# A change to a kernel

A Trainium2 kernel in raw Bass. Each change is traced through the code before it is run; then its result is given, and at the end why.

## The inputs

From the reference program:

~~~python
D_MODEL = 1024
BATCH = 1
SEQ = 256
DEPTH = 1
MLA_HEADS = 8
MLA_NOPE = 64
MLA_ROPE = 32
MLA_V = 64
MLA_QK = MLA_NOPE + MLA_ROPE
MLA_Q_RANK = 256
MLA_KV_RANK = 128
RET_HEADS = 4
RET_DK = 64
RET_DV = 128
CHUNK = 128
Q_BLOCK = 128
D_FF = 4 * D_MODEL
ROPE_BASE = 10000.0
EPS = 1e-5
MLA_WIDTH = MLA_HEADS * MLA_V
RET_WIDTH = RET_HEADS * RET_DV
MIX_WIDTH = MLA_WIDTH + RET_WIDTH
ALPHA = (2.0 * DEPTH) ** 0.25
BETA = (8.0 * DEPTH) ** -0.25
IN_SPLITS = (MLA_Q_RANK, MLA_KV_RANK, MLA_ROPE,
             RET_HEADS * RET_DK, RET_HEADS * RET_DK, RET_WIDTH, RET_WIDTH)
IN_WIDTH = sum(IN_SPLITS)
IN_OFFSETS = tuple(int(v) for v in np.cumsum(IN_SPLITS)[:-1])
N_META = 16
DN_HEADS = 4
DN_HEAD_DIM = 128
DN_WIDTH = DN_HEADS * DN_HEAD_DIM
DN_CONV = 4
DN_CHUNK = 64
SB_HEADS = 8
SB_HEAD_DIM = 64
SB_WIDTH = SB_HEADS * SB_HEAD_DIM
SB_BLOCK = 128
N_BRANCH = 2
IN_COLS = 4 * DN_WIDTH + 2 * DN_HEADS + 3 * SB_WIDTH + N_BRANCH * D_MODEL
COL_DN_V0 = 2 * DN_WIDTH
def setup_inputs(seed=0):
    out = dict(first_inputs(seed))
    for name, value in second_inputs(seed + 1).items():
        if name != "x":
            out[name + "_2"] = value
    return out
def setup_inputs(seed=0):
    import zlib
    import numpy as np
    out = dict(_drawn_inputs(seed))
    spreads = {}
    factors = {'b_ada': 5.507,
     'mla_q_norm': 8.0,
     'w_uq': 5.159,
     'mla_kv_norm': 8.0,
     'ret_gn_g': 8.0,
     'ret_gn_b': 33.669,
     'ln2_b': 2.765,
     'meta_tokens_2': 4.302,
     'b_gate_2': 8.0,
     'dn_a_log_2': 4.862,
     'dn_norm_g_2': 8.0,
     'ln1_b_2': 2.687,
     'router_group_b_2': 28.537,
     'router_expert_b_2': 32.023,
     'ln2_b_2': 2.852}
    for name, (base, spread) in spreads.items():
        noise = np.random.default_rng([zlib.crc32(name.encode()), seed]).standard_normal(out[name].shape)
        drawn = base * np.exp(spread * noise) if base else spread * noise
        out[name] = __import__('jax').numpy.asarray(drawn.astype(out[name].dtype))
    for name, factor in factors.items():
        out[name] = (out[name] * factor).astype(out[name].dtype)
    return out
~~~

## The kernel

This version passes the check below. Parts that the changes do not touch are left out, as marked.

~~~python
from collections import namedtuple
from contextlib import ExitStack
import numpy as np
import concourse.bass as bass
from concourse import mybir
ALU = mybir.AluOpType
ACT = mybir.ActivationFunctionType
AX = mybir.AxisListType.X
F32 = mybir.dt.float32
I32 = mybir.dt.int32
P = 128
DM = 1024
KD = DM // P
T = 2
NT = T * P
# ... lines 16 to 18 left out
QR, KVR, ROPE = 256, 128, 32
MH, NOPE, MV = 8, 64, 64
QK = NOPE + ROPE
RH, RDK, RDV = 4, 64, 128
# ... lines 23 to 28 left out
DH, DD = 4, 128
# ... lines 30 to 137 left out
def build(nc, IN, out):
    ctx = ExitStack()
    with ctx:
        def sb(name, shape, dt=F32):
            return ctx.enter_context(nc.sbuf_tensor(name, shape, dt))
        names = """
# ... lines 144 to 152 left out
            mod_ev flag sel xg xgv sct yv yh idx hrow xr0 landed9 perm entries
            """.split()
        S = namedtuple("Semaphores", names)(*[ctx.enter_context(nc.semaphore("s_" + n)) for n in names])
        landed = [S.landed0, S.landed1, S.landed2, S.landed3, S.landed4, S.landed5, S.landed6, S.landed7,
                  S.landed8, S.landed9]
        psum = ctx.enter_context(nc.psum_tensor("psum", [P, 8, 512], F32))
# ... lines 159 to 162 left out
        gnB = sb("gnB", [P, 2, RH * RDV])
        X = sb("X", [P, T, DM])
        hT = sb("hT", [P, KD, L2])
        small = sb("small", [P, 336])
        modc = sb("modc", [P, 48])
        SCR = 19456
        scr = sb("scr", [P, SCR])
        def C(name, a=0, b=None):
            o, k = CONST[name]
            return cst[:, o + a:o + (k if b is None else b)]
        def V(name, a=0, b=None):
            o, k = COLS[name]
            return col[:, o + a:o + (k if b is None else b)]
        def arena(off, *shape):
            n = int(np.prod(shape))
            assert off + n <= SCR, (off, n)
            a = scr[:, off:off + n]
            if len(shape) == 2:
                return a.rearrange("p (a b) -> p a b", b=shape[1])
            if len(shape) == 3:
                return a.rearrange("p (a b c) -> p a b c", b=shape[1], c=shape[2])
            return a
# ... lines 185 to 189 left out
        epsc = small[:, 40:41]
# ... lines 191 to 196 left out
        nmax = small[:, 80:96]
# ... lines 198 to 200 left out
        gmv = small[:, 176:192].rearrange("p (n s) -> p n s", s=2)
        grs = small[:, 192:200]
        gsd = small[:, 200:208]
# ... lines 204 to 208 left out
        rg = arena(2880, T, 512)
        qnat = arena(3904, T * 9, QK)
        qnat4 = scr[:, 3904:3904 + T * 9 * QK].rearrange("p (t h d) -> p t h d", t=T, d=QK)
        qT = arena(5632, MH, NT)
        kT = arena(7680, MH, NT)
        vN = arena(9728, T, 512)
        mixT = arena(10752, KD, NT)
        Sb = arena(12800, MH, NT)
        S0 = arena(14848, MH, P)
        PT = scr[:, 15872:15872 + 3072].rearrange("p (k h q) -> p k h q", k=3, h=MH)
        qcn = arena(12800, T, 384)
        qnT = arena(13568, 2, NT)
        kvnT = arena(14080, NT)
        wuq = arena(15872, 2, 768)
        wukv = arena(17408, 1024)
        trig = arena(18944, 4, 64)
        cosT = trig[:, 0, :].rearrange("p (t f) -> p t f", t=T)
# ... lines 226 to 236 stand in the diff
        TK = scr[:, 7680:15872].rearrange("p (j n w) -> p j n w", j=8, n=2)
        TWK = [[arena(5120, 512), arena(17664, 512)], [arena(18176, 512), arena(18688, 512)]]
        SK3 = arena(15872, 8, P)
        SK = scr[:, 16896:17664].rearrange("p (j n q) -> p j n q", j=2, n=3)
        p1s, u2s, vs, u3s, ysum = (arena(n, 512) for n in (4096, 4608, 17664, 18176, 18688))
        metaX = scr[0:META, 11776:11776 + DM]
        cB = arena(5632, DM)
        junk = arena(6656, DM)
# ... lines 245 to 275 left out
        b_ = lambda n: psum[:, n, :]
# ... lines 277 to 287 left out
        def rotary(eng, link, x, heads, half, step, tmp_a, tmp_b):
            x1, x2 = x[:, :, :, 0:half], x[:, :, :, half:2 * half]
            for t in range(T):
                cb = cosT[:, t:t + 1, 0:32:step].broadcast_to([P, heads, half])
                sb_ = sinT[:, t:t + 1, 0:32:step].broadcast_to([P, heads, half])
                a = tmp_a[:, 0:heads * half].rearrange("p (h d) -> p h d", d=half)
                b = tmp_a[:, heads * half:2 * heads * half].rearrange("p (h d) -> p h d", d=half)
                c = tmp_b[:, 0:heads * half].rearrange("p (h d) -> p h d", d=half)
                d = tmp_b[:, heads * half:2 * heads * half].rearrange("p (h d) -> p h d", d=half)
# ... lines 297 to 300 left out
                eng.tensor_tensor(x1[:, t], a, b, ALU.subtract)
# ... lines 302 to 691 left out
        def act_second(act, link, ln_sqrt, act_hT):
            sc = nc.scalar
            act.wait_ge(S.g2_mm, 1)
            sc.copy(sbv[:, 0, :], b_(6)).then_inc(S.g2_ev, 1)
# ... lines 696 to 700 left out
            sc.activation(t2, t4, ACT.Exp, scale=-1.0).then_inc(S.ex01, 1)
# ... lines 702 to 713 left out
            def norm_roots(first):
                for i in range(first, first + 4):
                    act.wait_ge(S.nsq, i + 1)
                    q = i < 4
                    sc.activation(nrm[:, i, :], psum[:, 4 + i % 4, 0:L2], ACT.Sqrt, bias=epsq if q else epsk,
                                  scale=float(DD) if q else 1.0).then_inc(S.nr, 1)
# ... lines 720 to 740 left out
            sc.activation(kdN, kdN, ACT.Exp).then_inc(S.ex01, 1)
# ... lines 742 to 754 left out
            sc.copy(M2[0:META, 1024:1088], psum[0:META, 5, 0:64]).then_inc(S.rd_a, 1)
# ... lines 756 to 765 left out
            sc.copy(M3[:, 0:1024], psum[:, 3:5, :].rearrange("p a b -> p (a b)")).then_inc(S.rd_a, 1)
# ... lines 767 to 769 left out
            def log_keep(g):
# ... lines 771 to 775 left out
                for j in range(5):
                    x = lk[4 * g + j] if j < 4 else lkm[g]
                    sc.activation(x, x, ACT.Ln, bias=1.0).then_inc(S.zl, 1)
            def weights(g):
                act.wait_ge(S.za, 5 * g + 1)
                sc.activation(lkm[g], psum[:, 4, 0:NT], ACT.Exp).then_inc(S.zw, 1)
                for j in range(4):
                    act.wait_ge(S.zk, 4 * g + j + 1)
                    sc.activation(lk[4 * g + j], zk_at(4 * g + j), ACT.Exp).then_inc(S.zw, 1)
            log_keep(0)
            act.wait_ge(S.os, 1)
            sc.activation(orn, oss, ACT.Sqrt, bias=epsk, scale=1.0 / DD).then_inc(S.os, 1)
# ... lines 788 to 798 left out
        def dve_second(dve, v, link, chain, residual, normalise, to_hT, proj_wait):
# ... lines 800 to 851 left out
                last = v.tensor_tensor_reduce(prob(M3, p), bank_prob(4, p, 6)[r], C("ident")[r, 0:(META if t == 2 else P)],
                                              1.0, 0.0, ALU.mult, ALU.add, dN[r, t, h:h + 1])
# ... lines 854 to 868 left out
            v.tensor_tensor(kdN[0:META, 2, :], psum[0:META, 6, META - 1:64:META], dN[0:META, 2, :],
                            ALU.subtract).then_inc(S.E01, 1)
# ... lines 871 to 882 left out
            for t in range(3):
                r = slice(0, META) if t == 2 else slice(0, P)
                n = META if t == 2 else P
                src = psum[r, t, :].rearrange("p (h d) -> p h d", d=P)
# ... lines 887 to 911 left out
            v.tensor_tensor(x8(M6), two(0), mask8("ident"), ALU.add)
            v.tensor_tensor(m4(M6), mt4(2), mask4("ident"), ALU.add).then_inc(S.rd_v, 1)
# ... lines 914 to 927 left out
            v.scalar_tensor_tensor(x8(M4), two(0), -1.0, mask8("ident"), ALU.mult, ALU.add).then_inc(S.rd_v, 1)
# ... lines 929 to 952 left out
            def mask(g, j):
# ... lines 954 to 962 left out
            for i in range(4):
# ... lines 964 to 967 left out
                v.tensor_tensor(M4[r, f], M1[r, f], psum[r, 0, :], ALU.subtract).then_inc(S.vn_v, 1)
# ... lines 969 to 1303 left out
                last = nc.tensor.transpose(psum[0:NE, 5, t * P:(t + 1) * P], comb[:, t, :], C("ident"))
# ... lines 1305 to 1349 left out
        def act_experts(act, link, ln_sqrt):
            act.wait_ge(S.rt_x, 1)
            nc.scalar.activation(gex[:, :, :], gex[:, :, :], ACT.Exp)
            nc.scalar.activation(ed[:, :, :], dl[:, :, :], ACT.Exp).then_inc(S.ex01, 1)
# ... lines 1354 to 1361 left out
        def gains_out(act, q):
            act.wait_ge(S.gains, q + 1)
            nc.scalar.copy(last_row[q], b_(3)).then_inc(S.gains_v, 1)
# ... lines 1365 to 1367 left out
        def act_gathered(act):
            def gathered(p):
                act.wait_ge(S.xg, p + 1)
                nc.scalar.copy(xg[p % 2][:, 0:4, :].rearrange("p k n -> p (k n)"), b_(0)).then_inc(S.xgv, 1)
# ... lines 1372 to 1390 left out
        def act_dense(act):
            act.wait_ge(S.hrow, 32)
            for s, e in enumerate(TURNS):
# ... lines 1394 to 1396 left out
                nc.scalar.copy(combB[:, e % 2, :], psum[:, 2 * (e % 2), 0:NT]).then_inc(S.cB_ev, 1)
# ... lines 1398 to 1401 left out
        def dve_experts(dve, v, link, chain, residual, normalise):
# ... lines 1403 to 1442 left out
            v.tensor_reduce(dl, m2.rearrange("p (t g) o -> p t (g o)", t=T), AX, ALU.add).then_inc(S.rt_x, 1)
# ... lines 1444 to 1457 left out
            v.tensor_scalar(rank_diag, C("ident")[0:RANKED, 0:RANKED], rank_col, None, ALU.mult).then_inc(S.cmb, 1)
# ... lines 1459 to 1464 left out
            v.tensor_scalar(alpha_i, C("ident"), ALPHA, None, ALU.mult)
# ... lines 1466 to 1494 left out
            def mean_and_gain(t):
                link(half_stats(t, 1))
                v.bn_aggr(mv[:, t, :], stat[:, t, :, :].rearrange("p n s -> p (n s)")).then_inc(S.ln_v, 1)
                dve.wait_ge(S.ln_v, ln_count(6, t))
# ... lines 1499 to 1504 left out
            def scale_and_shift(t):
                dve.wait_ge(S.ln_s, ln_count(6, t))
# ... lines 1507 to 1696 left out
        def _(sp):
            sp.dma_start(X[:, :, :], IN["x"].rearrange("(t p) d -> p t d", p=P)).then_inc(S.in_x, 16)
            sp.dma_start(C("ident"), IN["consts"][:, 0:P]).then_inc(S.in_cst, 16)
# ... lines 1700 to 1769 left out
            for n in range(2 * T):
                t, f = n // 2, slice(n % 2 * 512, (n % 2 + 1) * 512)
# ... lines 1772 to 1775 left out
        def _(pool):
            chain = [0]
            def link(ins):
                chain[0] += 1
                ins.then_inc(S.pool, 1)
                pool.wait_ge(S.pool, chain[0])
            def rows(i, buf, sem):
                pool.dma_start(rowB[:, buf, :, :], IN["rows"][i].partition_broadcast(P)).then_inc(sem, 16)
# ... lines 1784 to 1786 left out
            def affine(i, count):
                buf = i % 2
                pool.wait_ge((S.in_row0, S.in_row1)[buf], 16 * (i // 2 + 1))
                pool.wait_ge(S.xn_tr, tr_count(count, 1))
                g = rowB[:, buf, 0:1, :].broadcast_to([P, T, DM])
                b = rowB[:, buf, 1:2, :].broadcast_to([P, T, DM])
# ... lines 1793 to 1795 left out
            pool.dma_start(wuq[:, :, :], IN["w_uq"]).then_inc(S.in_mla, 16)
            pool.dma_start(wukv[:, :], IN["w_ukv"]).then_inc(S.in_mla, 16)
            pool.dma_start(gnB[:, :, :], IN["gn"].partition_broadcast(P)).then_inc(S.in_mla, 16)
# ... lines 1799 to 1802 left out
            rotary(nc.gpsimd, link, rqk[:, :, :].rearrange("p t (h d) -> p t h d", d=64), 8, 32, 1,
                   scr[:, 14848:15360], scr[:, 15360:15872]).then_inc(S.ret, 1)
            pool.wait_ge(S.ret, 1)
            nc.gpsimd.tensor_tensor(rkz[:, :, :], rqk[:, 0, 256:512].rearrange("p (h d) -> p h d", d=64),
                                    C("zeta").unsqueeze(2).broadcast_to([P, RH, RDK]), ALU.mult).then_inc(S.ret, 1)
            pool.wait_ge(S.rqkT, 2)
            nc.gpsimd.tensor_tensor(rqx[:, :, :], rqT[:, 0:2, P:NT], C("xi").rearrange("p (a b) -> p a b", a=2),
                                    ALU.mult).then_inc(S.ret, 1)
            pool.dma_start(wba[:, :, :], IN["w_ba"]).then_inc(S.in_dn, 16)
# ... lines 1812 to 1828 stand in the diff
            for f in range(FT):
                pool.wait_ge(S.ff_rl, f + 1)
                if f >= 16:
                    pool.wait_ge(S.y2_mm, (f - 16) // 2 + 1)
                nc.gpsimd.tensor_tensor(fTr[:, f % 16, :], frl[:, f % 4, :], frl[:, f % 4, :], ALU.mult)\
                    .then_inc(S.ff_sq, 1)
            affine(3, 3)
            pool_tail(pool, link, affine, rows)
        @block.tensor
        def _(pe):
            mm = nc.tensor.matmul
            def keep_warm(bank, count, width=512):
                for _ in range(count):
                    mm(psum[:, bank, 0:width], C("ident"), C("neg").broadcast_to([P, width]),
                       start=True, stop=True)
            def transposes(i, first=0, end=T):
                for t in range(first, end):
# ... lines 1846 to 1851 left out
                    for k in range(KD):
                        last = nc.tensor.transpose(psum[:, 2 * t + k // 4, (k % 4) * P:(k % 4 + 1) * P],
                                                   X[:, t, k * P:(k + 1) * P], C("ident"))
                    last.then_inc(S.xn_tr, 1)
            def out_proj(name, src, norm, pairs):
                for half in range(2):
                    landed_wait(pe, AT[name] + half)
                for t in range(T):
                    for half in range(2):
# ... lines 1861 to 1863 left out
                        for k in range(KD):
                            if t == 0 and half == 0 and k % 2 == 0:
                                pe.wait_ge(pairs, k // 2 + 1)
                            last = mm(b_(4 + 2 * t + half), src[:, k, t * P:(t + 1) * P], w[:, k, :],
# ... lines 1868 to 1880 left out
            for half in range(2):
                last = mm(b_(4 + half), C("ident")[0:1, 0:1].broadcast_to([1, P]), crow[:, half * 512:(half + 1) * 512],
# ... lines 1883 to 1910 left out
            pe.wait_ge(S.ret, 1)
            pe.wait_ge(S.pj_ev_a, 1)
            pe.wait_ge(S.pj_ev_v, 1)
            for a in range(4):
                for t in range(T):
                    last = nc.tensor.transpose(psum[:, 2 + a // 2, (a % 2) * NT + t * P:(a % 2) * NT + (t + 1) * P],
                                               rqk[:, t, a * P:(a + 1) * P], C("ident"))
            last.then_inc(S.rqk_tr, 1)
            pe.wait_ge(S.qn, 1)
            for a in range(3):
                for t in range(T):
                    last = nc.tensor.transpose(psum[:, a // 2, (a % 2) * NT + t * P:(a % 2) * NT + (t + 1) * P],
                                               qcn[:, t, a * P:(a + 1) * P], C("ident"))
# ... lines 1924 to 1926 left out
            for k in range(KD):
                last = nc.tensor.transpose(psum[:, 5, k * META:(k + 1) * META], metaX[:, k * P:(k + 1) * P],
                                           C("ident")[0:META, 0:META])
            last.then_inc(S.rqk_tr, 1)
            pe.wait_ge(S.rqkT, 2)
            for t in range(T):
                for h in range(RH):
                    r = slice(64 * (h % 2), 64 * (h % 2) + 64)
# ... lines 1935 to 1938 left out
            pe.wait_ge(S.ret, 2)
            pe.wait_ge(S.pj_ev_v, 3)
            for h in range(RH):
                r = slice(64 * (h % 2), 64 * (h % 2) + 64)
# ... lines 1943 to 1945 left out
            pe.wait_ge(S.qnT, 1)
            pe.wait_ge(S.in_mla, 48)
            for i, (t, half) in enumerate(((0, 0), (0, 1), (1, 0), (1, 1))):
                if i == 2:
                    pe.wait_ge(S.meta_h, 1)
                if i == 3:
                    pe.wait_ge(S.pj_ev_v, 4)
                for k in range(2):
# ... lines 1954 to 1971 stand in the diff
            for par in range(2):
                r = slice(64 * par, 64 * par + 64)
                for t in range(T):
                    for a in range(2):
                        h = 2 * a + par
                        o = psum[:, 2 + par, (2 * t + a) * P:(2 * t + a + 1) * P]
                        last = mm(o, rsT[:, 4 * par + 2 * t + a, :], rv[:, t, h * P:(h + 1) * P],
                                  start=True, stop=(t == 0))
# ... lines 1980 to 1999 stand in the diff
            for part in range(2):
                for h in range(4 * part, 4 * part + 4):
                    last = mm(psum[:, 4 + h // 2, (h % 2) * NT:(h % 2 + 1) * NT], qT[0:QK, h, P:NT], kT[0:QK, h, :],
                              start=True, stop=True)
                last.then_inc(S.sc, 1)
            pe.wait_ge(S.mod_ev, 1)
            for h in range(MH):
                last = mm(psum[:, h // 4, (h % 4) * P:(h % 4 + 1) * P], qT[0:QK, h, 0:P], kT[0:QK, h, 0:P],
                          start=True, stop=True)
            last.then_inc(S.sc, 1)
            pe.wait_ge(S.ro_n, 1)
            ada(5)
            ada(6)
            pe.wait_ge(S.mod_ev, 2)
            ada(7)
            for part in range(2):
                pe.wait_ge(S.sm, part + 1)
                for k in range(2):
                    for h in range(4 * part, 4 * part + 4):
                        last = nc.tensor.transpose(psum[:, 4 + 2 * k + part, (h % 4) * P:(h % 4 + 1) * P],
                                                   Sb[:, h, k * P:(k + 1) * P], C("ident"))
            last.then_inc(S.p_tr, 1)
            pe.wait_ge(S.mod_ev, 3)
            ada(8)
            pe.wait_ge(S.sm, 3)
            for h in range(MH):
                last = nc.tensor.transpose(psum[:, h // 4, (h % 4) * P:(h % 4 + 1) * P], S0[:, h, :], C("ident"))
            last.then_inc(S.p_tr, 1)
            pe.wait_ge(S.gated, 1)
            pe.wait_ge(S.mod_ev, 5)
            for a in range(4):
                for t in range(T):
                    last = nc.tensor.transpose(psum[:, 2 + a // 2, (a % 2) * NT + t * P:(a % 2) * NT + (t + 1) * P],
                                               ro[:, t, a * P:(a + 1) * P], C("ident"))
            last.then_inc(S.rg_mm, 1)
            pe.wait_ge(S.p_ev, 3)
            ada(9)
            for h in range(MH):
                r = slice(64 * (h % 2), 64 * (h % 2) + 64)
                i = h // 2
                o = psum[r, 6 + i // 2, (i % 2) * NT:(i % 2 + 1) * NT]
                mm(o[:, 0:P], vN[:, 0, h * 64:(h + 1) * 64], PT[:, 0, h, :], start=True, stop=True)
                mm(o[:, P:NT], vN[:, 0, h * 64:(h + 1) * 64], PT[:, 1, h, :], start=True, stop=False)
                last = mm(o[:, P:NT], vN[:, 1, h * 64:(h + 1) * 64], PT[:, 2, h, :], start=False, stop=True)
            last.then_inc(S.pv_mm, 1)
            def gate_rows(i, first, bank):
                pe.wait_ge(S.mod2, i + 1)
                for k in range(KD):
                    last = mm(psum[:, bank + k // 4, (k % 4) * P:(k % 4 + 1) * P],
                              modc[:, first + k:first + k + 1].broadcast_to([P, P]), C("ident"), start=True, stop=True)
# ... lines 2050 to 2121 left out
        def _(act):
            chain = [0]
            def link(ins):
                chain[0] += 1
                ins.then_inc(S.act, 1)
                act.wait_ge(S.act, chain[0])
            def ln_sqrt(i, t):
                act.wait_ge(S.ln_v, ln_count(i, t))
                nc.scalar.activation(sd[:, t:t + 1], mv[:, t, 1:2], ACT.Sqrt, bias=epsc).then_inc(S.ln_s, 1)
            def features(i, t, ks, A1, B1):
                act.wait_ge(S.xn_tr, tr_count(i, t))
                for k in ks:
                    last = nc.scalar.activation(hT[:, k, tok(t)],
                                                psum[:, 2 * t + k // 4, (k % 4) * P:(k % 4 + 1) * P],
                                                ACT.Identity, bias=B1[:, k:k + 1], scale=A1[:, k:k + 1])
# ... lines 2137 to 2145 left out
            nc.scalar.activation(csil, V("c"), ACT.Silu).then_inc(S.silu_c, 1)
            for t in range(T):
                act.wait_ge(S.xn_tr, tr_count(1, t))
                for half in range(2):
                    ins = nc.scalar.copy(hT[:, 4 * half:4 * half + 4, tok(t)],
                                         b_(2 * t + half).rearrange("p (k n) -> p k n", n=P))
            link(ins)
            def modulate(k):
                act.wait_ge(S.mod1, k + 1)
                nc.scalar.activation(hT[:, k, META:L2], hT[:, k, META:L2], ACT.Identity, bias=B1[:, k:k + 1],
                                     scale=A1[:, k:k + 1]).then_inc(S.hk, 1)
# ... lines 2157 to 2159 left out
            nc.scalar.activation(sd[0:META, 0:1], mv[0:META, 0, 1:2], ACT.Sqrt, bias=epsc[0:META]).then_inc(S.meta_s, 1)
# ... lines 2161 to 2166 left out
            nc.scalar.copy(rqk[:, 1, :], b_(3)).then_inc(S.pj_ev_a, 1)
            act.wait_ge(S.pj_mm, 4)
            nc.scalar.copy(pj[:, 1, :], psum[:, 1, 0:416]).then_inc(S.pj_ev_a, 1)
            act.wait_ge(S.pj_ev_a, 2)
            act.wait_ge(S.pj_ev_v, 2)
            for t in range(T):
                nc.scalar.activation(Sb[:, 2 * t, :], pj[:, t, 0:QR], ACT.Square, accum_out=ssq[:, t:t + 1])
                ins = nc.scalar.activation(Sb[:, 2 * t + 1, 0:KVR], pj[:, t, QR:QR + KVR], ACT.Square,
                                           accum_out=ssq[:, 2 + t:3 + t])
                link(ins)
            link(nc.scalar.activation(rq[:, 0:2], ssq[:, 0:2], ACT.Sqrt, bias=epsc, scale=1.0 / QR))
            nc.scalar.activation(rq[:, 2:4], ssq[:, 2:4], ACT.Sqrt, bias=epsc, scale=1.0 / KVR).then_inc(S.rms_sq, 1)
            act.wait_ge(S.pj_mm, 6)
            nc.scalar.copy(rv[:, 1, :], b_(5)).then_inc(S.pj_ev_a, 1)
            act.wait_ge(S.rqk_tr, 1)
            for a in range(2):
                nc.scalar.copy(rqT[:, 2 * a:2 * a + 2, :], b_(2 + a)).then_inc(S.rqkT, 1)
            act.wait_ge(S.rqk_tr, 2)
            for k in range(KD):
                last = nc.scalar.activation(hT[:, k, 0:META], psum[:, 5, k * META:(k + 1) * META], ACT.Identity,
                                            bias=V("be", k, k + 1), scale=V("ge", k, k + 1))
            last.then_inc(S.meta_h, 1)
            act.wait_ge(S.used, AT["head"] + KD)
            nc.scalar.activation(rg[:, 1, :], b_(7), ACT.Silu).then_inc(S.pj_ev_a, 1)
            act.wait_ge(S.pj_ev_v, 4)
            nc.scalar.activation(rg[:, 0, :], rg[:, 0, :], ACT.Silu).then_inc(S.rg_s, 2)
            act.wait_ge(S.rg_mm, 1)
            nc.scalar.copy(rSt[:, :, :], psum[:, 4, 0:256]).then_inc(S.rS, 1)
            for i, (t, half) in enumerate(((0, 0), (0, 1), (1, 0), (1, 1))):
# ... lines 2196 to 2213 stand in the diff
                h = 2 * a + par
                last = nc.scalar.activation(ro[:, t, h * P:(h + 1) * P], psum[:, 2 + par, (i % 4) * P:(i % 4 + 1) * P],
                                            ACT.Identity, bias=gnbias[:, i:i + 1], scale=grs[:, i:i + 1])
            last.then_inc(S.ro_n, 1)
# ... lines 2218 to 2224 stand in the diff
            act.wait_ge(S.p_tr, 1)
            nc.scalar.copy(PT[:, 1, :, :], psum[:, 4:6, :].rearrange("p a b -> p (a b)")).then_inc(S.p_ev, 1)
            act.wait_ge(S.rg_mm, 2)
            nc.scalar.copy(mixT[:, 4:8, :], psum[:, 2:4, :].rearrange("p a b -> p (a b)")).then_inc(S.g_ev, 1)
            act.wait_ge(S.pv_mm, 1)
            nc.scalar.copy(mixT[:, 0:2, :], b_(6)).then_inc(S.mix_ev, 1)
            act.wait_ge(S.gt_mm, 1)
            nc.scalar.copy(gtB[:, 0, :], psum[:, 2:4, :].rearrange("p a b -> p (a b)")).then_inc(S.gtB, 1)
            ln_sqrt(2, 0)
            ln_sqrt(2, 1)
            act_hT(2)
            for f in range(FT):
# ... lines 2237 to 2244 left out
                if f == 3:
                    act.wait_ge(S.gt_mm, 2)
                    nc.scalar.copy(gtB[:, 1, :], psum[:, 4:6, :].rearrange("p a b -> p (a b)")).then_inc(S.gtB, 1)
            ln_sqrt(3, 0)
            ln_sqrt(4, 0)
            features(3, 0, range(4), V("ge"), V("be")).then_inc(S.hT0, 1)
            ln_sqrt(3, 1)
            features(3, 0, range(4, KD), V("ge"), V("be")).then_inc(S.hT0, 1)
            ln_sqrt(4, 1)
            features(3, 1, range(4, KD), V("ge"), V("be")).then_inc(S.hT, 1)
            act_second(act, link, ln_sqrt, act_hT)
        @block.vector
        def _(dve):
            chain = [0]
            def link(ins):
                chain[0] += 1
                ins.then_inc(S.dve, 1)
                dve.wait_ge(S.dve, chain[0])
            v = nc.vector
            def moments(i, t):
# ... lines 2265 to 2267 left out
                v.bn_aggr(mv[:, t, :], stat[:, t, :, :].rearrange("p n s -> p (n s)")).then_inc(S.ln_v, 1)
            def normalise(i, t, rows=None):
                dve.wait_ge(S.ln_s, ln_count(i, t))
                link(v.reciprocal(rstd[:, t:t + 1], sd[:, t:t + 1]))
                if rows is None:
                    v.tensor_scalar(X[:, t, :], X[:, t, :], mv[:, t, 0:1], rstd[:, t:t + 1],
                                    ALU.subtract, ALU.mult).then_inc(S.xn, 1)
                else:
                    link(v.scalar_tensor_tensor(X[:, t, :], X[:, t, :], mv[:, t, 0:1], rows[:, 0, :],
                                                ALU.subtract, ALU.mult))
# ... lines 2278 to 2285 left out
            link(v.memset(epsc, EPS))
# ... lines 2287 to 2291 left out
            def modulation(k):
                n = AT["head"] + k
                landed_wait(dve, n)
                for i in range(2):
                    last = v.tensor_tensor_reduce(junk, ring_at(n)[:, DM * i:DM * (i + 1)], cB, 1.0, 0.0, ALU.mult,
                                                  ALU.add, modc[:, 8 * i + k:8 * i + k + 1])
                    link(last)
                link(v.tensor_tensor(modc[:, k:k + 9:8], modc[:, k:k + 9:8], V("b_ada")[:, k:k + 9:8], ALU.add))
                v.scalar_tensor_tensor(A1[:, k:k + 1], modc[:, 8 + k:9 + k], 1.0, V("g0", k, k + 1), ALU.add, ALU.mult)
                link(v.scalar_tensor_tensor(B1[:, k:k + 1], modc[:, 8 + k:9 + k], 1.0, V("b0", k, k + 1),
                                            ALU.add, ALU.mult))
                v.tensor_tensor(B1[:, k:k + 1], B1[:, k:k + 1], modc[:, k:k + 1], ALU.add).then_inc(S.mod1, 1)
# ... lines 2304 to 2315 left out
            v.tensor_scalar(metaX, metaX, mv[0:META, 0, 0:1], rstd[0:META, 0:1],
                            ALU.subtract, ALU.mult).then_inc(S.meta_n, 1)
# ... lines 2318 to 2325 left out
            for a, turn in ((0, 0.25), (1, 0.0)):
                link(v.tensor_scalar(kk[:, a, :], ang, float(1.0 / (2 * np.pi)), turn, ALU.mult, ALU.add))
                link(v.tensor_scalar(kk[:, a, :], kk[:, a, :], R, None, ALU.add))
                link(v.tensor_scalar(kk[:, a, :], kk[:, a, :], R, None, ALU.subtract))
# ... lines 2330 to 2341 left out
            def take(c):
                dve.wait_ge(S.used, ada_chunk(c) + 1)
                if c > 4:
                    dve.wait_ge(S.mod_ev, c - 4)
                link(v.tensor_tensor(diag, psum[:, ADA_BANK[c], 0:P].rearrange("p (m j) -> p m j", m=4),
                                     C("eye32").unsqueeze(1).broadcast_to([P, 4, 32]), ALU.mult))
                last = v.tensor_reduce(modc[:, 4 * c:4 * c + 4], diag, AX, ALU.add)
                last.then_inc(S.mod_ev, 1)
            dst = [pj, rqk, rv, rg]
# ... lines 2351 to 2361 left out
                last = v.tensor_scalar(qcn[:, t, QR:384], pj[:, t, QR:384], rq[:, 2 + t:3 + t], None, ALU.mult)
            last.then_inc(S.qn, 1)
            proj_out(2)
            v.memset(qnat4[:, :, 8, 0:64], 0.0)
            v.tensor_copy(qnat4[:, :, 8, 64:QK], pj[:, :, 384:416])
            dve.wait_ge(S.qn_tr, 1)
            for k in range(2):
                v.tensor_scalar(qnT[:, k, :], psum[:, 0, k * NT:(k + 1) * NT], V("qg", k, k + 1), None, ALU.mult)
# ... lines 2370 to 2375 stand in the diff
                                       C("decay", 256 * t, 256 * t + 256).unsqueeze(1).broadcast_to([P, T, 256]),
                                       ALU.mult)
                last.then_inc(S.sT, 1)
# ... lines 2379 to 2384 stand in the diff
                    last = v.bn_stats(gst[:, 4 * par + n, :], psum[:, 2 + par, n * P:(n + 1) * P])
            link(last)
# ... lines 2387 to 2397 stand in the diff
            take(4)
            scale = QK ** -0.5
            mask = C("causal").unsqueeze(1).broadcast_to([P, 4, P])
            mask2 = C("causal").unsqueeze(1).broadcast_to([P, 2, P])
            for part in range(2):
                heads = slice(4 * part, 4 * part + 4)
# ... lines 2404 to 2441 stand in the diff
            take(9)
            dve.wait_ge(S.mod_ev, 6)
            link(v.tensor_tensor(modc[:, 24:40], modc[:, 24:40], V("b_ada", 24, 40), ALU.add))
            link(v.tensor_scalar(modc[:, 32:40], modc[:, 32:40], 1.0, None, ALU.add))
            link(v.tensor_tensor(A1, modc[:, 32:40], V("g1"), ALU.mult))
            link(v.tensor_tensor(B1, modc[:, 32:40], V("b1"), ALU.mult))
            link(v.tensor_tensor(B1, B1, modc[:, 24:32], ALU.add))
            def residual(t, gate, y_wait, alpha=ALPHA):
                for half in range(2):
                    y_wait(t, half)
                    f = slice(half * 512, (half + 1) * 512)
# ... lines 2453 to 2459 left out
                v.bn_aggr(mv[:, t, :], stat[:, t, :, :].rearrange("p n s -> p (n s)")).then_inc(S.ln_v, 1)
# ... lines 2461 to 2474 left out
            take(10)
            take(11)
            dve.wait_ge(S.mod_ev, 8)
            v.tensor_tensor(modc[:, 40:48], modc[:, 40:48], V("b_ada", 40, 48), ALU.add).then_inc(S.mod2, 1)
            def weight_sums(j):
# ... lines 2480 to 2486 left out
                v.tensor_tensor(T3, b22, b12, ALU.subtract)
                link(v.tensor_tensor(T1, b12, b11, ALU.subtract))
                link(v.tensor_tensor(T2, b22, T1, ALU.subtract))
                v.tensor_tensor(T4, b21, T2, ALU.subtract)
            def token_sums(j):
# ... lines 2492 to 2494 left out
                v.tensor_tensor(S3, a11, a21, ALU.subtract)
                link(v.tensor_tensor(S1, a21, a22, ALU.add))
                link(v.tensor_tensor(S2, S1, a11, ALU.subtract))
                v.tensor_tensor(S4, a12, S2, ALU.subtract).then_inc(S.ff_st, 1)
# ... lines 2499 to 2506 left out
            def ffn_out(t, half, part, bank):
                f = slice(half * 512, (half + 1) * 512)
                y = ysum
                link(v.tensor_tensor(y, part, b_(bank), ALU.add))
# ... lines 2511 to 2513 left out
            def ffn_moments(t):
                v.bn_aggr(mv[:, t, :], stat[:, t, :, :].rearrange("p n s -> p (n s)")).then_inc(S.ln_v, 1)
# ... lines 2516 to 2631 left out
~~~

## The check

Each version is built for the chip and then run in the instruction-level simulator with its race detector on. The run must end, and the outputs must be finite and agree with the reference within bounds. A version can fail by a data race, a semaphore race, a deadlock, NaN or inf, wrong values, a read of memory that it has not written, or a refusal by the build. The simulator fills memory that was never written with NaN and refuses most reads of bytes that still belong to an earlier tile.

## Change 1, to the kernel above

~~~diff
--- before.py
+++ after.py
@@ -226,11 +226,12 @@
         sinT = trig[:, 1, :].rearrange("p (t f) -> p t f", t=T)
         rtmp = scr[:, 14848:15872].rearrange("p (n t w) -> p n t w", n=2, t=T)
         rqT = arena(5632, 4, NT)
-        rsT = arena(6656, 8, P)
+        rsT = arena(832, 8, P)
         rqx = arena(10752, 2, P)
         rkz = arena(11008, RH, RDK)
         rSt = arena(11264, 2, P)
         ro = arena(832, T, 512)
+        rgb = arena(15872, T, 512)
         gtB = arena(5632, 2, DM)
         fTr = arena(0, 16, NT)
         frl = arena(4096, 4, NT)
@@ -1812,17 +1813,20 @@
             pool.dma_start(sm2[:, 160:168], IN["dn_rows"].partition_broadcast(P)).then_inc(S.in_dn, 16)
             pool.dma_start(dnG, IN["dn_g"].partition_broadcast(P)).then_inc(S.in_dn, 16)
             rows(1, 1, S.in_row1)
+            pool.wait_ge(S.in_mla, 48)
+            pool.wait_ge(S.rg_s, 2)
+            pool.wait_ge(S.rot, 1)
+            g = gnB[:, 0:1, :].broadcast_to([P, T, 512])
+            b = gnB[:, 1:2, :].broadcast_to([P, T, 512])
+            link(nc.gpsimd.tensor_tensor(rgb[:, :, :], rg[:, :, :], b, ALU.mult))
+            link(nc.gpsimd.tensor_tensor(rg[:, :, :], rg[:, :, :], g, ALU.mult))
+            pool.wait_ge(S.ro_n, 1)
+            link(nc.gpsimd.tensor_tensor(ro[:, :, :], ro[:, :, :], rg[:, :, :], ALU.mult))
+            nc.gpsimd.tensor_tensor(ro[:, :, :], ro[:, :, :], rgb[:, :, :], ALU.add).then_inc(S.gated, 1)
+            pool.wait_ge(S.pv_mm, 1)
             affine(0, 1)
             pool.wait_ge(S.affine, 1)
             rows(2, 0, S.in_row0)
-            pool.wait_ge(S.in_mla, 48)
-            pool.wait_ge(S.ro_n, 1)
-            g = gnB[:, 0:1, :].broadcast_to([P, T, 512])
-            b = gnB[:, 1:2, :].broadcast_to([P, T, 512])
-            link(nc.gpsimd.tensor_tensor(ro[:, :, :], ro[:, :, :], g, ALU.mult))
-            link(nc.gpsimd.tensor_tensor(ro[:, :, :], ro[:, :, :], b, ALU.add))
-            pool.wait_ge(S.rg_s, 2)
-            nc.gpsimd.tensor_tensor(ro[:, :, :], ro[:, :, :], rg[:, :, :], ALU.mult).then_inc(S.gated, 1)
             affine(1, 2)
             pool.wait_ge(S.affine, 2)
             rows(3, 1, S.in_row1)
@@ -1954,18 +1958,31 @@
                     last = mm(psum[:, UQ_BANK[i], 0:384], qnT[:, k, t * P:(t + 1) * P],
                               wuq[:, k, half * 384:(half + 1) * 384], start=(k == 0), stop=(k == 1))
                 last.then_inc(S.uq_mm, 1)
+            pe.wait_ge(S.uq_ev, 2)
+            for t in range(T):
+                last = mm(b_(t), kvnT[:, t * P:(t + 1) * P], wukv[:, 512:1024], start=True, stop=True)
+                last.then_inc(S.knope, 1)
             for i in range(4):
                 if i == 0:
                     pe.wait_ge(S.pj_ev_a, 4)
                 elif i == 1:
                     pe.wait_ge(S.rS, 1)
                 else:
-                    pe.wait_ge(S.kn_ev, i - 1)
+                    pe.wait_ge(S.kn_ev, i + 1)
                 for hh in range(2):
                     h = 2 * i + hh
                     last = mm(psum[0:64, KN_BANK[i % 2], hh * NT:(hh + 1) * NT], wukv[:, h * 64:(h + 1) * 64], kvnT,
                               start=True, stop=True)
                 last.then_inc(S.knope, 1)
+            pe.wait_ge(S.rot, 1)
+            pe.wait_ge(S.uq_ev, 4)
+            pe.wait_ge(S.kn_ev, 6)
+            for h in range(9):
+                for t in range(T):
+                    b = 4 + h // 2 if h < MH else 0
+                    last = nc.tensor.transpose(psum[0:QK, b, (h % 2) * NT + t * P:(h % 2) * NT + (t + 1) * P],
+                                               qnat4[:, t, h, :], C("ident"))
+            last.then_inc(S.rot_tr, 1)
             pe.wait_ge(S.sT, 2)
             pe.wait_ge(S.rS, 1)
             pe.wait_ge(S.ret, 3)
@@ -1980,20 +1997,6 @@
                         if t == 1:
                             last = mm(o, rqx[r, a, :], rSt[r, a, :], start=False, stop=True)
                 last.then_inc(S.ro_mm, 1)
-            pe.wait_ge(S.uq_ev, 2)
-            for t in range(T):
-                last = mm(b_(t), kvnT[:, t * P:(t + 1) * P], wukv[:, 512:1024], start=True, stop=True)
-                last.then_inc(S.knope, 1)
-            pe.wait_ge(S.rot, 1)
-            pe.wait_ge(S.uq_ev, 4)
-            pe.wait_ge(S.kn_ev, 5)
-            for h in range(9):
-                for t in range(T):
-                    b = 4 + h // 2 if h < MH else 0
-                    last = nc.tensor.transpose(psum[0:QK, b, (h % 2) * NT + t * P:(h % 2) * NT + (t + 1) * P],
-                                               qnat4[:, t, h, :], C("ident"))
-            last.then_inc(S.rot_tr, 1)
-            pe.wait_ge(S.kn_ev, 6)
             ada(4)
             pe.wait_ge(S.rotT_v, 1)
             pe.wait_ge(S.rotT_a, 1)
@@ -2196,18 +2199,18 @@
                 act.wait_ge(S.uq_mm, i + 1)
                 nc.scalar.copy(qnat4[:, t, 4 * half:4 * half + 4, :],
                                psum[:, UQ_BANK[i], 0:384].rearrange("p (h d) -> p h d", d=QK)).then_inc(S.uq_ev, 1)
+            for t in range(T):
+                act.wait_ge(S.knope, 1 + t)
+                nc.scalar.copy(vN[:, t, :], b_(t)).then_inc(S.kn_ev, 1)
             for i in range(4):
-                act.wait_ge(S.knope, i + 1)
+                act.wait_ge(S.knope, i + 3)
                 nc.scalar.copy(kT[0:64, 2 * i:2 * i + 2, :], psum[0:64, KN_BANK[i % 2], :]).then_inc(S.kn_ev, 1)
-            for t in range(T):
-                act.wait_ge(S.knope, 5 + t)
-                nc.scalar.copy(vN[:, t, :], b_(t)).then_inc(S.kn_ev, 1)
-            act.wait_ge(S.ln_v, 3)
-            nc.scalar.activation(gsd, gmv[:, :, 1], ACT.Sqrt, bias=epsc).then_inc(S.ln_s, 1)
             act.wait_ge(S.rot_tr, 1)
             nc.scalar.copy(kT[64:QK, :, :], psum[64:QK, 0:1, 0:NT].broadcast_to([32, MH, NT]))
             nc.scalar.copy(qT[0:QK, 6:8, :], psum[0:QK, 7, :].rearrange("p (a b) -> p a b", a=2))\
                 .then_inc(S.rotT_a, 1)
+            act.wait_ge(S.ln_v, 3)
+            nc.scalar.activation(gsd, gmv[:, :, 1], ACT.Sqrt, bias=epsc).then_inc(S.ln_s, 1)
             act.wait_ge(S.gnb, 1)
             for i in range(8):
                 par, t, a = i // 4, i // 2 % 2, i % 2
@@ -2218,7 +2221,7 @@
             for i, (buf, first, n) in enumerate(((Sb, 8, 0), (Sb, 8, 4), (S0, 0, 0))):
                 act.wait_ge(S.nm, i + 1)
                 for h in range(n, n + 4 if i < 2 else MH):
-                    last = nc.scalar.activation(buf[:, h, :], buf[:, h, :], ACT.Exp,
+                    last = nc.scalar.activation(buf[:, h, :], buf[:, h, :], ACT.Exp, scale=-1.0,
                                                 bias=nmax[:, first + h:first + h + 1],
                                                 accum_out=rsum[:, first + h:first + h + 1])
                 last.then_inc(S.ex, 1)
@@ -2370,6 +2373,7 @@
             v.tensor_scalar(kvnT, psum[:, 1, 0:NT], V("kvg"), None, ALU.mult).then_inc(S.qnT, 1)
             proj_out(3)
             dve.wait_ge(S.rs_mm, 1)
+            dve.wait_ge(S.ret, 2)
             for t in range(T):
                 last = v.tensor_tensor(rsT[:, 4 * t:4 * t + 4, :].rearrange("p (t a) b -> p t (a b)", t=T),
                                        b_(2 + t).rearrange("p (t w) -> p t w", t=T),
@@ -2379,6 +2383,12 @@
             dve.wait_ge(S.uq_ev, 4)
             dve.wait_ge(S.sT, 2)
             rotary(v, link, qnat4[:, :, :, 64:QK], 9, 16, 2, scr[:, 14336:14624], scr[:, 18432:18720]).then_inc(S.rot, 1)
+            dve.wait_ge(S.rot_tr, 1)
+            dve.wait_ge(S.ret, 3)
+            for i in range(3):
+                last = v.tensor_copy(qT[0:QK, 2 * i:2 * i + 2, :],
+                                     psum[0:QK, 4 + i, :].rearrange("p (a b) -> p a b", a=2))
+            last.then_inc(S.rotT_v, 1)
             for par in range(2):
                 dve.wait_ge(S.ro_mm, par + 1)
                 for n in range(4):
@@ -2387,11 +2397,6 @@
             for i in range(8):
                 last = v.bn_aggr(gmv[:, i, :], gst[:, i, :])
             last.then_inc(S.ln_v, 1)
-            dve.wait_ge(S.rot_tr, 1)
-            for i in range(3):
-                last = v.tensor_copy(qT[0:QK, 2 * i:2 * i + 2, :],
-                                     psum[0:QK, 4 + i, :].rearrange("p (a b) -> p a b", a=2))
-            last.then_inc(S.rotT_v, 1)
             dve.wait_ge(S.ln_s, 3)
             link(v.reciprocal(grs, gsd))
             v.scalar_tensor_tensor(gnbias, gmv[:, :, 0], -1.0, grs, ALU.mult, ALU.mult).then_inc(S.gnb, 1)
@@ -2404,38 +2409,36 @@
                 dve.wait_ge(S.sc, part + 1)
                 for a in range(2 * part, 2 * part + 2):
                     src = b_(4 + a).rearrange("p (h k) -> p h k", k=NT)
-                    v.tensor_scalar(Sb[:, 2 * a:2 * a + 2, 0:P], src[:, :, 0:P], scale, None, ALU.mult)
-                    last = v.scalar_tensor_tensor(Sb[:, 2 * a:2 * a + 2, P:NT], src[:, :, P:NT], scale, mask2,
-                                                  ALU.mult, ALU.add)
+                    v.tensor_scalar(Sb[:, 2 * a:2 * a + 2, 0:P], src[:, :, 0:P], -scale, None, ALU.mult)
+                    last = v.scalar_tensor_tensor(Sb[:, 2 * a:2 * a + 2, P:NT], src[:, :, P:NT], -scale, mask2,
+                                                  ALU.mult, ALU.subtract)
                 link(last)
-                link(v.tensor_reduce(nmax[:, 8 + 4 * part:12 + 4 * part], Sb[:, heads, :], AX, ALU.max))
-                v.tensor_scalar(nmax[:, 8 + 4 * part:12 + 4 * part], nmax[:, 8 + 4 * part:12 + 4 * part], -1.0, None,
-                                ALU.mult).then_inc(S.nm, 1)
+                v.tensor_reduce(nmax[:, 8 + 4 * part:12 + 4 * part], Sb[:, heads, :], AX, ALU.min).then_inc(S.nm, 1)
+            take(5)
+            dve.wait_ge(S.mod_ev, 2)
+            v.tensor_tensor(modc[:, 16:24], modc[:, 16:24], V("b_ada", 16, 24), ALU.add).then_inc(S.mod2, 1)
             dve.wait_ge(S.sc, 3)
             for a in range(2):
                 last = v.scalar_tensor_tensor(S0[:, 4 * a:4 * a + 4, :], b_(a).rearrange("p (h k) -> p h k", k=P),
-                                              scale, mask, ALU.mult, ALU.add)
+                                              -scale, mask, ALU.mult, ALU.subtract)
             link(last)
-            link(v.tensor_reduce(nmax[:, 0:8], S0[:, :, :], AX, ALU.max))
-            v.tensor_scalar(nmax[:, 0:8], nmax[:, 0:8], -1.0, None, ALU.mult).then_inc(S.nm, 1)
+            v.tensor_reduce(nmax[:, 0:8], S0[:, :, :], AX, ALU.min).then_inc(S.nm, 1)
             def normal(i, buf, heads, cols, w):
                 dve.wait_ge(S.ex, i)
                 link(v.reciprocal(rinv[:, cols], rsum[:, cols]))
                 n = cols.stop - cols.start
                 v.tensor_tensor(buf[:, heads, :], buf[:, heads, :], rinv[:, cols].unsqueeze(2).broadcast_to([P, n, w]),
                                 ALU.mult).then_inc(S.sm, 1)
-            take(5)
-            dve.wait_ge(S.mod_ev, 2)
-            v.tensor_tensor(modc[:, 16:24], modc[:, 16:24], V("b_ada", 16, 24), ALU.add).then_inc(S.mod2, 1)
             normal(1, Sb, slice(0, 4), slice(8, 12), NT)
+            normal(2, Sb, slice(4, 8), slice(12, 16), NT)
             take(6)
-            normal(2, Sb, slice(4, 8), slice(12, 16), NT)
+            dve.wait_ge(S.p_tr, 1)
+            v.tensor_copy(PT[:, 2, :, :], psum[:, 6:8, :].rearrange("p a (b c) -> p (a b) c", c=P)).then_inc(S.p_ev, 1)
             normal(3, S0, slice(0, 8), slice(0, 8), P)
             take(7)
-            dve.wait_ge(S.p_tr, 1)
-            v.tensor_copy(PT[:, 2, :, :], psum[:, 6:8, :].rearrange("p a (b c) -> p (a b) c", c=P)).then_inc(S.p_ev, 1)
             take(8)
             dve.wait_ge(S.p_tr, 2)
+            dve.wait_ge(S.gated, 1)
             v.tensor_copy(PT[:, 0, :, :], psum[:, 0:2, :].rearrange("p a (b c) -> p (a b) c", c=P)).then_inc(S.p_ev, 1)
             dve.wait_ge(S.pv_mm, 1)
             v.tensor_copy(mixT[:, 2:4, :], b_(7).rearrange("p (a b) -> p a b", a=2)).then_inc(S.mix_ev, 1)
~~~

### Trace

1. Hunks in order.
- Arenas: `rsT` moves from 6656 to 832 (832..1856); new `rgb` covers 15872..16896.
- Pool: the gate block moves ahead of `affine(0, 1)`. It now makes `rgb = rg*b`, `rg = rg*g`, `ro = ro*rg`, `ro += rgb`, with new waits `rot` 1 and `pv_mm` 1.
- PE: the v matmuls (banks 0, 1) move before the k matmuls. The `rot_tr` transposes move before the `ro_mm` matmuls. `kn_ev` thresholds change.
- Act: `vN` copies precede `kT` copies; the `gsd` root follows the rotT copies; Exp takes `scale=-1.0`.
- DVE: wait `ret` 2 is added before `rsT`; the `qT` copies move before bn_stats with wait `ret` 3; scores are negated and min-reduced; `take(5)`, `take(6)`, `normal(2)` and the `PT[:, 2]` copy are reordered; `gated` 1 is awaited before `PT[:, 0]`.

2. Does `rsT` at 832 destroy live data? The `pj`, `rqk`, `rv` declarations are left out. `pj` is T*416 = 832 wide, `rg` starts at 2880, and `dst = [pj, rqk, rv, rg]`, which fits 0, 832, 1856, 2880 and puts `rqk` at 832..1856. Readers of `rqk` are the PE transposes before `rqk_tr` 1, the Pool rotary (`ret` 1) and `rkz` from `rqk[:, 0, 256:512]` (`ret` 2). DVE waits `rs_mm` 1, issued on PE after those transposes; the Trainium skill's TensorE page says matmuls complete in program order. The new `dve.wait_ge(S.ret, 2)` covers Pool. `rqx` reads `rqT`, not `rqk`. Under that layout nothing live is overwritten.

3. `ro` has the same bytes as `rsT`. Act writes `ro` after `gnb` 1, which DVE gives after waiting `ro_mm` 1 and 2. Those increments come on PE after the matmuls that read `rsT`, so the write is ordered.

4. `qT` is 5632..7680; `rqT` is 5632..6656, under heads 0..3. DVE now writes `qT` heads 0..5 before `ro_mm`. Which instructions still read `rqT`? The `ro_mm` matmuls read `rsT`, `rv`, `rqx` and `rSt` only. The rs matmuls precede `rot_tr` on PE, and Pool's `rqx` read ends with `ret` 3, which is awaited. Act writes heads 6 and 7 (7168..7680), once part of old `rsT`; new `rsT` is elsewhere, and DVE's earlier `junk` there precedes `rot`, hence `rot_tr`. Closed.

5. `knope` and `kn_ev` counts. PE: v t=0 gives 1, t=1 gives 2, k i=0..3 give 3..6. Act: `1 + t` waits for 1, 2; `i + 3` waits for 3..6. `kn_ev`: v 1, 2; k 3, 4, 5, 6. PE at i=2 waits `i + 1` = 3, the copy of k i=0, whose bank `KN_BANK[0]` is reused. At i=3 it waits 4, the copy of i=1. Both match.

6. Banks. `UQ_BANK` and `KN_BANK` values are left out. The v matmuls enter banks 0 and 1 behind `uq_ev` 2, as that block did before. The earlier qn transposes in banks 0 and 1 were read before `qnT` 1. `rot_tr` writes banks 4..7 and 0, behind `uq_ev` 4 and `kn_ev` 6, so every uq, k and v copy is complete, the v copy from bank 0 included. `pj_ev_a` 4 and `rS` 1 were awaited at i=0 and i=1. `ro_mm` uses banks 2 and 3, behind `sT` 2. `ada(4)` formerly followed `kn_ev` 6 directly; that wait is now earlier on the same queue, so it still holds. `rot_tr` and `ada(4)` had the same relative order before.

7. Can the new PE order hang? `rot` 1 needs `uq_ev` 4 and `sT` 2. `sT` needs `rs_mm` (earlier on PE) and `ret` 2. `kn_ev` 6 needs only `knope` 1..6. After `rot_tr`, DVE waits `ret` 3, which Pool reaches through `rqkT` 2 from Act; this is ahead of the gate block. Then DVE gives `rotT_v`, Act gives `rotT_a`, and PE meanwhile finishes `ro_mm`. bn_stats give `ln_v` 3, Act the root as `ln_s` 3, DVE `gnb`, Act `ro_n`. No arrow points back. PE writes bank 3 while DVE reads bank 2 for par 0, different banks.

8. Pool. `rg` is finished behind `rg_s` 2, and `gnB` behind `in_mla` 48. `rgb` overlaps `wuq` (15872..17408); the last `wuq` reader is `uq_mm` 4, then `uq_ev` 4, then `rot` 1, which Pool waits. `rgb` is read from `rg` before `rg` is overwritten, with `link` waiting on completion between them. `ro*rg` is also linked before the add. Algebra: ro*(rg*g) + rg*b = (ro*g + b)*rg. All operands are SBUF, legal for GPSIMD, and each written before it is read.

9. `PT` k=0 is 15872..16896, exactly `rgb`; k=1 begins at 16896. DVE waits `gated` 1, raised by the instruction that last reads `rgb`, before writing `PT[:, 0]`. `PT[:, 1]` and `PT[:, 2]` cover `wukv`, whose last matmul precedes `p_tr` on PE. No overlap is left unordered.

10. Does `affine(0, 1)` behind `pv_mm` 1 close a cycle? `pv_mm` needs `gated` 1 (already raised by Pool), `mod_ev` 5 and `p_ev` 3. None of the printed lines leading there touches `S.affine`. The residual that uses X comes after `pv_mm` on DVE; its waits are left out. `rows(2, 0, ...)` still follows `affine` 1.

11. Softmax signs. `Sb = s*(-scale) - mask`, the negative of the old value. Min over it equals minus the old max, so `nmax` holds what the removed -1 multiply produced. Exp(-1*Sb + nmax) = exp(old - max). The unmasked half gets -scale, and `S0` is treated alike. `nm` still rises once per part, three in total, each on the reduce itself; the reduce's inputs are linked. The Exp's in-place write follows that reduce.

12. DVE tail against PE. `take(5)` needs `ada(5)`, behind `sc` 3 and `ro_n`; neither needs `nm` 3, so DVE proceeds. It gives `mod_ev` 2, PE goes to `ada(7)`. `normal(1)`, `normal(2)` give `sm` 1, 2. PE transposes part 0 into banks 4 and 6 at `sm` 1: both parts' score reads precede `normal(1)` on DVE, so bank 6 is free. `take(6)` gives `mod_ev` 3 from the earlier `ada(6)`. `p_tr` 1 needs `sm` 2 only, so DVE copies `PT[:, 2]`, then `normal(3)` gives `sm` 3. PE has run `ada(8)` after `mod_ev` 3, waits `sm` 3, gives `p_tr` 2. `take(7)`, `take(8)` give 4, 5. `gated` 1 needs `ro_n` only. `p_ev` reaches 3 with Act's copy, and pv writes banks 6 and 7 after `PT[:, 2]` left them.

13. `modc[:, 16:24]` is chunks 4 and 5; the bias add waits `mod_ev` 2, then `mod2` 1 as before. Later takes write columns from 24 on, and each awaits its predecessor by `c - 4`.

14. Weighing: no fault came out. The riskiest access is the new `rsT` write over `rqk`, closed by `dve.wait_ge(S.ret, 2)` with `rs_mm` 1; next is `PT[:, 0]` over `rgb`, closed by `dve.wait_ge(S.gated, 1)`. What remains is the unprinted declarations and bank tables. The forecast is that the version passes.

Verdict before the run: it passes the check (chance of passing: 90 in 100).

### Result

The version passed the check. It also gave the right result on a Trainium2 chip.

## Why change 1 passed

A near version failed with a data race:

~~~text
RaceCondition: Single-core race (core 0)
WRITE(scr) without proper synchronization with prior op READ(scr) which is Pool instruction #25, but this WRITE is only synchronized with Pool instructions through #24.
Prior Instruction I-1116 :  PL TensorTensor wait:S[s_rqkT]>=2 out=[dt.float32@scr_set+10752:[[19456, 128], [1, 256]]] in=[dt.float32@scr_set+5760:[[19456, 128], [256, 2], [1, 128]], dt.float32@cst_set+1024:[[2763, 128], [1, 256]]] op=AluOpType.mult  update:S[s_ret]++1
Current Instruction I-7066 : DVE TensorCopy wait:S[s_rot_tr]>=1 out=[dt.float32@scr_set+5632:[[19456, 96], [1, 512]]] in=[dt.float32@psum_set+2048:[[4096, 96], [1, 512]]] 
~~~

From that version to this one:

~~~diff
--- before.py
+++ after.py
@@ -227,5 +227,5 @@
         rtmp = scr[:, 14848:15872].rearrange("p (n t w) -> p n t w", n=2, t=T)
         rqT = arena(5632, 4, NT)
-        rsT = arena(6656, 8, P)
+        rsT = arena(832, 8, P)
         rqx = arena(10752, 2, P)
         rkz = arena(11008, RH, RDK)
@@ -2374,4 +2374,5 @@
             proj_out(3)
             dve.wait_ge(S.rs_mm, 1)
+            dve.wait_ge(S.ret, 2)
             for t in range(T):
                 last = v.tensor_tensor(rsT[:, 4 * t:4 * t + 4, :].rearrange("p (t a) b -> p t (a b)", t=T),
@@ -2384,4 +2385,5 @@
             rotary(v, link, qnat4[:, :, :, 64:QK], 9, 16, 2, scr[:, 14336:14624], scr[:, 18432:18720]).then_inc(S.rot, 1)
             dve.wait_ge(S.rot_tr, 1)
+            dve.wait_ge(S.ret, 3)
             for i in range(3):
                 last = v.tensor_copy(qT[0:QK, 2 * i:2 * i + 2, :],
~~~

The change copies `qT` heads 0 to 5 out of PSUM before `ro_mm`. `qT` (5632 to 7680) lies over `rqT` (5632 to 6656), which Pool reads at 5760 to make `rqx`. `rot_tr` does not cover that read: before it, PE's printed waits on `ret` reach only 2 (`pe.wait_ge(S.ret, 2)`), and `rqx` raises the third. `dve.wait_ge(S.ret, 3)` covers it.

The near version lacks that line. Its message names exactly this pair: the Pool TensorTensor with input `scr_set+5760` and `update:S[s_ret]++1`, and the DVE TensorCopy to `scr_set+5632` that waits only `s_rot_tr`, synchronized through Pool #24 when #25 is needed. In the kernel before the change the copies followed `dve.wait_ge(S.ro_mm, par + 1)`, and PE had waited `ret` 3 before `ro_mm`.

The near version also kept `rsT` at 6656 to 7680, under `qT` heads 4 to 7, while the `ro_mm` matmuls still had to read it. Its run stopped on the other pair, so this one is read from the code, not run. `arena(832, 8, P)` removes it, and `dve.wait_ge(S.ret, 2)` keeps the new place clear of Pool's `rkz` read of `rqk`. The rule, taken from the message and the wait counts: an overwrite of bytes that another engine reads needs a wait covering that engine's last read.

The trace in hindsight. The forecast was right. Step 4 decided it: it asked who still reads `rqT` and closed Pool's `rqx` read with `ret` 3, the pair in the near version's message. Steps 2 and 3 close the `rsT` move.
One statement of step 12 is false. Step 12: "`gated` 1 needs `ro_n` only"; the gate block also waits `in_mla` 48, `rg_s` 2 and `rot` 1. All are met without `gated`, so no cycle follows.
Step 2 rested on an inferred layout of `pj`, `rqk` and `rv`; step 6 on unprinted bank tables; step 10 on unprinted `residual` waits. The clean run settles those doubts for this version.

To carry over. When copies into an arena are moved ahead of a matmul group whose completion used to order them, list every engine that still reads the overlapped bytes and check that the remaining wait counts reach each last read.
